# A change to a kernel

A Trainium2 kernel in raw Bass. Each change is traced through the code before it is run; then its result is given, and at the end why.

## The inputs

From the reference program:

~~~python
D_MODEL = 1024
BATCH = 1
SEQ = 512
DEPTH = 1
GRID_W = 64
CTX_LEN = 256
N_HEADS = 8
N_KV_HEADS = 2
HEAD_DIM = 64
GQA_GROUP = N_HEADS // N_KV_HEADS
ATT_WIDTH = N_HEADS * HEAD_DIM
KV_WIDTH = N_KV_HEADS * HEAD_DIM
CONV_WIDTH = D_MODEL - ATT_WIDTH
CONV_GROUPS = 8
CONV_K = 3
WINDOW = 128
BLOCK = 128
ROPE_THETA = 10000.0
N_EXPERTS = 16
EC_CAPACITY_FACTOR = 2
D_EXPERT = 1024
EPS = 1e-6
IN_WIDTH = ATT_WIDTH + 2 * KV_WIDTH + 3 * CONV_WIDTH
SPLIT_POINTS = [ATT_WIDTH, ATT_WIDTH + KV_WIDTH, ATT_WIDTH + 2 * KV_WIDTH,
                ATT_WIDTH + 2 * KV_WIDTH + CONV_WIDTH, ATT_WIDTH + 2 * KV_WIDTH + 2 * CONV_WIDTH]
DEPTH_2 = 2
N_MIXERS = 2
N_POOL_LAYERS = (DEPTH_2 + 1) // 2
N_MLA_LAYERS = DEPTH_2 // 2
POOL_WINDOWS = (2, 4, 8, 16)
N_POOL_GROUPS = len(POOL_WINDOWS)
POOL_GROUP = D_MODEL // N_POOL_GROUPS
N_HEADS_2 = D_MODEL // 128
QK_NOPE = 128
QK_ROPE = 64
QK_HEAD = QK_NOPE + QK_ROPE
V_HEAD = 128
Q_LORA = 3 * D_MODEL // 4
Q_BLOCK = 128
def setup_inputs(seed=0):
    out = dict(first_inputs(seed))
    for name, value in second_inputs(seed + 1).items():
        if name != "x":
            out[name + "_2"] = value
    return out
def setup_inputs(seed=0):
    import zlib
    import numpy as np
    out = dict(_drawn_inputs(seed))
    spreads = {}
    factors = {'ctx': 3.254,
     'b_ada': 4.1,
     'sink': 8.0,
     'g_ffn': 2.806,
     'mla_q_norm_2': 8.0,
     'mla_kv_norm_2': 7.184,
     'mla_q_head_norm_2': 8.0,
     'mla_k_head_norm_2': 8.0}
    for name, (base, spread) in spreads.items():
        noise = np.random.default_rng([zlib.crc32(name.encode()), seed]).standard_normal(out[name].shape)
        drawn = base * np.exp(spread * noise) if base else spread * noise
        out[name] = __import__('jax').numpy.asarray(drawn.astype(out[name].dtype))
    for name, factor in factors.items():
        out[name] = (out[name] * factor).astype(out[name].dtype)
    return out
~~~

## The kernel

This version passes the check below. Parts that the changes do not touch are left out, as marked.

~~~python
from contextlib import ExitStack
import numpy as np
import concourse.bass as bass
from concourse import mybir
F32 = mybir.dt.float32
F32R = mybir.dt.float32r
I32 = mybir.dt.int32
ALU = mybir.AluOpType
ACT = mybir.ActivationFunctionType
AX_X = mybir.AxisListType.X
P = 128
T = 512
C = 256
D = 1024
KD = D // P
H, HD = 8, 64
NB = T // P
E, SLOTS = 16, 64
PAIRS = E // 2
F2 = 2816
KF = F2 // P
HALF_KF = KF // 2
MH, NOPE, ROPE = 8, 128, 64
KQ, KKV = 6, 2
EPS = 1e-6
# ... lines 26 to 32 stand in the diff
          ("kh_nope", 1), ("kh_rope", 1), ("g_final", KD)]
COL, NCOLS = {}, 0
for _n, _k in _names:
    COL[_n] = (NCOLS, _k)
    NCOLS += _k
_tables = [("ident", P), ("turn", P), ("lower", H), ("one_row", 15), ("two_rows", 14), ("slot", SLOTS), ("inv_freq", 1), ("rcount", 15)]
# ... lines 39 to 78 left out
def build(nc, A, out):
    st = ExitStack()
    with st:
        sem_names = []
        def sem(name):
            sem_names.append(name)
            return st.enter_context(nc.semaphore(name))
        base = 16512
        def place(name, shape, dt, at):
            return nc.alloc_sbuf_tensor_at(name, shape, dt, offset=base + at)
        def up(n):
            return (n + 31) // 32 * 32
        KB = 1024
        TILE = T * 4
        X0, HH, HL, G = 0, 16 * KB, 32 * KB, 48 * KB
        ST = G + KF * 2 * TILE
        WH = ST + STAGE * WIDE * 4
        WL = WH + 2 * WIDE * 4
        TM = WL + 2 * WIDE * 4
        CO = TM + 11 * TILE
        x = place("x", [P, KD, T], F32, X0)
        hH = place("hH", [P, KD, T], F32R, HH)
        hL = place("hL", [P, KD, T], F32R, HL)
# ... lines 102 to 105 left out
        rstd = place("rstd", [P, T], F32, TM + TILE)
# ... lines 107 to 109 left out
        sg = place("sg", [P, 2, T], F32, TM + 7 * TILE)
        gf = place("gf", [P, 2, T], F32, TM + 9 * TILE)
        cols = place("cols", [P, NCOLS], F32, CO)
# ... lines 113 to 118 left out
        stat = place("stat", [P, 64], F32, c2 + 544 + 256 + 96)
# ... lines 120 to 127 left out
        accc = place("accc", [P, 2, 1024], F32, G + 48 * KB)
        qT = place("qT", [P, 4, T], F32, G + 56 * KB)
        kT = place("kT", [P, T + C], F32, G + 64 * KB)
        vT = place("vT", [P, T + C], F32, G + 67 * KB)
        V = place("V", [P, 6, P], F32, G + 70 * KB)
        conv = place("conv", [P, 4, T], F32, G + 73 * KB)
# ... lines 134 to 153 stand in the diff
        wr = place("wr", [P, KD, E], F32, TM + 7 * TILE)
        gH = place("gH", [P, KF, T], F32R, G)
        gL = place("gL", [P, KF, T], F32R, G + KF * TILE)
        s1 = place("s1", [P, 2, T], F32, G)
        s2 = place("s2", [P, 2, T], F32, G + 2 * TILE)
        hp = place("hp", [P, KD, T], F32, G + 4 * TILE)
# ... lines 160 to 183 left out
        pb = [st.enter_context(nc.psum_tensor(f"pb{i}", [P, 512], F32)) for i in range(8)]
        def col(name, k=0):
            return cols[:, COL[name][0] + k:COL[name][0] + k + 1]
        def tab(name, n=None):
            a, k = TAB[name]
            return tabs[:, a:a + (n or k)]
        small_loaded, x_loaded, ctx_loaded = sem("small_loaded"), sem("x_loaded"), sem("ctx_loaded")
        ones_set = sem("ones_set")
        ada_landed = [sem(f"ada_landed{i}") for i in range(4)]
        cond_ready, adac_added, ada_added = sem("cond_ready"), sem("adac_added"), sem("ada_added")
        mod_summed, mod_ready, gain_ready = sem("mod_summed"), sem("mod_ready"), sem("gain_ready")
        strip_landed = [sem(f"strip_landed{i}") for i in range(STAGE)]
        strip_hi, strip_lo, strip_used = sem("strip_hi"), sem("strip_lo"), sem("strip_used")
# ... lines 197 to 202 stand in the diff
        turned, rope_part, rope_done = sem("turned"), sem("rope_part"), sem("rope_done")
        v_turned, v_ready, conv_part = sem("v_turned"), sem("v_ready"), sem("conv_part")
        cat_hi, cat_lo = sem("cat_hi"), sem("cat_lo")
        scored, row_max, masked, bias_ready = sem("scored"), sem("row_max"), sem("masked"), sem("bias_ready")
# ... lines 207 to 216 stand in the diff
        xsT_act, xsT_dve, sil_done, hid_done = sem("xsT_act"), sem("xsT_dve"), sem("sil_done"), sem("hid_done")
        hid_turned, hidT_act, hidT_dve = sem("hid_turned"), sem("hidT_act"), sem("hidT_dve")
        y_act, y_dve, scattered, x_added = sem("y_act"), sem("y_dve"), sem("scattered"), sem("x_added")
        pool_step, wide_step, x_pooled = sem("pool_step"), sem("wide_step"), sem("x_pooled")
        pos_loaded, mask_loaded, angle, sines = sem("pos_loaded"), sem("mask_loaded"), sem("angle"), sem("sines")
        hq_sq, hq_summed, hq_std, hq_rstd, hq_out = sem("hq_sq"), sem("hq_summed"), sem("hq_std"), sem("hq_rstd"), sem("hq_out")
        kr_cleared, gained, select_loaded, spread = sem("kr_cleared"), sem("gained"), sem("select_loaded"), sem("spread")
        out_stored = sem("out_stored")
        W_IN, W_OUT, FFN1A = 0, 18, 26
# ... lines 226 to 249 left out
        T_MOUT = T_MV + 8
        T_FFN2B = T_MOUT + KD
        NCTX, NX, NH2, NFIN, N1A, NMA, N2A, N1B, NMB, NQL, NKL, N2B = range(12)
        KT = [KD] * 9 + [KQ, KKV, KD]
# ... lines 254 to 263 stand in the diff
        UNITS = [(n, a, j) for n in range(NB) for a in range(4) for j in range(2)]
        def keys(n):
            return max(0, n - 1) * P, min(NB, n + 2) * P
        def block_at(u):
            return u // 8 if 0 <= u < len(UNITS) and u % 8 == 7 else None
        GAIN = {N1A: "ffn1a", NMA: "mixa", N2A: "ffn2a", N1B: "ffn1b", NMB: "mixb", N2B: "ffn2b"}
# ... lines 270 to 272 left out
        def count(it, before, per, n):
            return before * per + n if it is None else it * per + (before * per + n)
        def bank(tile):
            return 2 * (tile % 2)
        def shifted(n, it, by=4):
            return n if it is None else it * by + n
        S2 = (0, 1, 6, 7)
        LAG = 3
        POOL_ORDER = (3, 0, 1, 2)
        ROT_AT = {1: 0, 3: 1, 4: 2, 5: 3, 6: 4}
        def b_units(u):
# ... lines 284 to 289 stand in the diff
        @block.sync
        def _(sp):
            sp.dma_start(cols[:, :], A["cols"]).then_inc(small_loaded, 16)
            sp.dma_start(tabs[:, :], A["tabs"]).then_inc(small_loaded, 16)
            sp.dma_start(ctx[:, :, :], A["ctx"].rearrange("p (k t) -> p k t", k=KD)).then_inc(ctx_loaded, 16)
            sp.dma_start(x[:, :, :], A["x"].rearrange("p (k t) -> p k t", k=KD)).then_inc(x_loaded, 16)
            sp.dma_start(rope[:, :, :], A["rope"].rearrange("p (k t) -> p k t", k=2)).then_inc(small_loaded, 16)
            sp.dma_start(window[:, :], A["window"]).then_inc(small_loaded, 16)
            def ada(a):
                if a >= 4:
                    sp.wait_ge(ada_added, a - 3)
                sp.dma_start(adaw[:, a % 4, :], A["w_ada"][(a % 8) * P:(a % 8) * P + P, (a // 8) * 1024:(a // 8) * 1024 + 1024])\
                  .then_inc(ada_landed[a % 4], 16)
            def strip(n, src, it=None):
                if n >= STAGE:
                    sp.wait_ge(strip_lo, shifted(n - STAGE + 1, it))
                sp.dma_start(stage[:, n % STAGE, 0:width[n]], src).then_inc(strip_landed[n % STAGE], 16)
            def ffn_tiles(n0, f, it):
                for j in range(2):
                    g = j if it is None else it * 2 + j
                    strip(n0 + 2 * j, A["gate"][f][g], it)
                    strip(n0 + 2 * j + 1, A["up"][f][g], it)
# ... lines 312 to 326 left out
            for n in range(8):
                strip(W_OUT + n, A["w_out"][n])
                if n == 3:
                    sp.wait_ge(rope_done, 5)
# ... lines 331 to 352 stand in the diff
            ffn(FFN2A, 1)
            ffn(FFN1B, 2)
            for n in range(9):
                strip(M_IN + n, A["mla_in"][n])
            sp.wait_ge(strip_used, M_IN)
            sp.dma_start(posi[:, :], A["positions"]).then_inc(pos_loaded, 16)
            sp.dma_start(select[:, :, :], A["select"].rearrange("h (k p) -> h k p", p=P)).then_inc(select_loaded, 16)
# ... lines 360 to 363 left out
            sp.wait_ge(h_lo, LO0[N2B])
            sp.dma_start(cmask[:, :], A["causal"]).then_inc(mask_loaded, 16)
# ... lines 366 to 368 left out
            sp.wait_ge(out_taken, T_FFN2B + KF + KD)
            sp.dma_start(out, x[:, :, :].rearrange("p k t -> p (k t)")).then_inc(out_stored, 16)
            sp.wait_ge(out_stored, 16)
# ... lines 372 to 388 left out
        def _(act):
            def hi(n, it=None):
                if n >= N_STRIPS:
                    return
                landed = 16 * (n // STAGE + 1)
                act.wait_ge(strip_landed[n % STAGE], shifted(landed, it, 16))
                if n >= 2:
                    act.wait_ge(strip_used, shifted(n - 1, it))
                act.activation(wH[:, n % 2, 0:width[n]], stage[:, n % STAGE, 0:width[n]], ACT.Copy).then_inc(strip_hi, 1)
            def square(q, k, src, seen=None):
                if SS0[q] + k >= 2:
                    act.wait_ge(ssq_done, SS0[q] + (k if k >= 2 else 0))
                act.activation(sq[:, (SQ0[q] + k) % 2, 0:WID[q]], src, ACT.Square).then_inc(sq_done, 1)
# ... lines 402 to 408 left out
            def norm_hi(q, dst, shift=None):
                for k in range(KT[q]):
                    act.wait_ge(h_raw, RAW0[q] + k + 1)
# ... lines 412 to 416 left out
                    ins.then_inc(h_hi, 1)
            def prepare(q, k, src, gain, it=None):
                g = k if it is None else it * 2 + k
                act.wait_ge(ssq_done, shifted(SS0[q] + k, it, 2) if k or it is not None else SS0[q])
                act.activation(sq[:, (SQ0[q] + k) % 2, :], src[:, g, :], ACT.Square).then_inc(sq_done, 1)
                a = COL[gain][0]
                scale = cols[:, a + k:a + k + 1] if it is None else cols[:, bass.ds(it * 2 + (a + k), 1)]
                dst = (nH if q == NQL else hH)[:, g, :]
                act.activation(dst, src[:, g, :], ACT.Copy, scale=scale).then_inc(h_hi, 1)
            def ffn(n0, t0, f, q):
                def inner(tile, it):
                    act.wait_ge(gate_ready, shifted(f * KF + tile + 1, it, 2))
                    act.activation(sg[:, tile % 2, :], hraw[:, tile % 2, :], ACT.Silu).then_inc(silu_done, 1)
# ... lines 430 to 444 stand in the diff
                def added(m, it):
                    act.wait_ge(out_taken, shifted(t0 + KF + m + 1, it, 2))
                    if FOLDED[q1]:
                        prepare(q1, m, x, GAIN[q1], it)
                    else:
                        act.wait_ge(ssq_done, shifted(SS0[q1] + m, it, 2) if m or it is not None else SS0[q1])
# ... lines 451 to 465 left out
            act.activation(stat[:, 0:16], cols[:, 0:16], ACT.Silu).then_inc(cond_ready, 1)
# ... lines 467 to 490 left out
            def att_exp(u):
# ... lines 492 to 495 left out
                act.activation(p, p, ACT.Exp, bias=stat[:, 16 + u % 4:17 + u % 4], scale=SCALE1,
                               accum_out=stat[:, 20 + u % 4:21 + u % 4]).then_inc(exp_done, 1)
            def att_turned(u):
# ... lines 499 to 502 left out
                act.activation(PT[:, j, 0:4, a * P:(a + 1) * P],
                               pb[4 + 2 * (u % 2)][:, :].rearrange("p (k q) -> p k q", k=4), ACT.Copy).then_inc(pt_act, 1)
# ... lines 505 to 508 left out
            for u in range(len(UNITS) + LAG + 2):
                if u < len(UNITS):
                    att_context(u)
                if 1 <= u <= len(UNITS):
                    att_exp(u - 1)
                if 0 <= u - LAG < len(UNITS):
                    att_turned(u - LAG)
                if block_at(u - LAG - 2) is not None:
# ... lines 517 to 523 stand in the diff
                    else:
                        square(q, s, x[:, s, :])
            residual_squares(W_OUT, T_OUT, NH2)
            root(NH2, D)
            act.wait_ge(mod_ready, 6)
            norm_hi(NH2, h2, shift=24)
            for k in range(KD):
# ... lines 531 to 533 left out
                act.activation(h2t[:, tt, for_half * 512:(for_half + 1) * 512], pb[for_half][:, :], ACT.Copy).then_inc(h2t_ready, 1)
                if k == 1:
                    act.wait_ge(lmax, 2)
                    for i in range(NB):
                        act.activation(af[:, i, :], pb[4][:, i * E:(i + 1) * E], ACT.Exp, bias=stat[:, 4 + i:5 + i], scale=1.0,
                                       accum_out=stat[:, 8 + i:9 + i]).then_inc(aff_exp, 1)
            def tokens_out(it, p):
                act.wait_ge(gathered, count(it, p, 2, 1))
                act.activation(xs[:, 0:512], pb[6][:, :], ACT.Copy).then_inc(xs_act, 1)
            def tokens_turned(it, p):
                act.wait_ge(xs_turned, count(it, p, 2, 1))
                act.activation(xsT[:, 0:4, :], pb[2][:, :].rearrange("p (k s) -> p k s", k=4), ACT.Copy).then_inc(xsT_act, 1)
            def silu(it, p):
                act.wait_ge(exp_used, count(it, p, 24, 16))
                for half in range(2):
                    act.activation(sil[:, half * 512:(half + 1) * 512], pb[half][:, :], ACT.Silu).then_inc(sil_done, 1)
            def hidden_turned(it, p):
                act.wait_ge(hid_turned, count(it, p, 2, 1))
                act.activation(hidT[:, 0:4, :], pb[0][:, :].rearrange("p (k s) -> p k s", k=4), ACT.Copy).then_inc(hidT_act, 1)
            def expert_out(it, p):
                act.wait_ge(exp_used, count(it, p, 24, 24))
                act.activation(xs[:, 0:512], pb[4][:, :], ACT.Copy).then_inc(y_act, 1)
                act.wait_ge(pg_turned, count(it, p, 1, 1))
                act.activation(pickgT[:, :], pb[6][:, :], ACT.Copy).then_inc(pgT_ready, 1)
            tokens_out(None, 0)
            tokens_turned(None, 0)
            with act.Fori(0, PAIRS - 1) as i:
                silu(i, 0)
                tokens_out(i, 1)
                hidden_turned(i, 0)
                tokens_turned(i, 1)
                expert_out(i, 0)
# ... lines 566 to 578 stand in the diff
                hi(POOL + n + 2)
            act.wait_ge(strip_used, POOL + 4)
            for m in range(KD):
                act.wait_ge(x_pooled, m + 1)
                prepare(N2A, m, x, "ffn2a")
# ... lines 584 to 662 left out
        def _(pe):
# ... lines 664 to 670 left out
            def norm_sum(q):
                pe.wait_ge(ssq_done, SS0[q] + KT[q] + 1)
                if q:
                    pe.wait_ge(std_done, q)
                else:
                    pe.wait_ge(ones_set, 2)
                pe.matmul(pb[6][:, 0:WID[q]], ones[:, :], ssq[:, 0:WID[q]], start=True, stop=True).then_inc(norm_summed, 1)
# ... lines 678 to 744 left out
            def att_turn(u):
                tiles = len(kv_tiles[UNITS[u][0]])
# ... lines 747 to 752 left out
                for k in range(tiles):
                    dst = pb[4 + 2 * (u % 2)][:, k * P:(k + 1) * P] if k < 4 else pb[5][:, 0:P]
                    mm = pe.transpose(dst, prob[:, u % 4, k * P:(k + 1) * P], tab("ident"))
                mm.then_inc(p_turned, 1)
            def att_values(n):
# ... lines 758 to 764 left out
                tiles = len(kv_tiles[n])
# ... lines 766 to 776 left out
                    att_values(block_at(u - LAG - 1))
            pe.wait_ge(cat_lo, 4)
            pe.wait_ge(att_lo, NB)
            for s in range(KD):
# ... lines 781 to 797 stand in the diff
                        mm = pe.transpose(pb[5][0:E, i * P:(i + 1) * P], af[:, i, :], tab("ident"))
                    mm.then_inc(aff_turned, 1)
            pe.wait_ge(top_step, 20)
            for i in range(NB):
                mm = pe.transpose(pb[5][:, i * E:(i + 1) * E], pos[:, i * P:(i + 1) * P], tab("ident", E)[0:E, :])
            mm.then_inc(pos_turned, 1)
            pe.wait_ge(h2t_ready, 8)
            def gather(it, p):
                pe.wait_ge(pick_ready, count(it, p, 1, 1))
# ... lines 807 to 811 left out
            def turn_tokens(it, p):
                for half, copied in enumerate((xs_act, xs_dve)):
                    pe.wait_ge(copied, count(it, p, 1, 1))
# ... lines 815 to 818 left out
            def scatter(it, p, k):
                if k == 0:
                    pe.wait_ge(pgT_ready, count(it, p, 1, 1))
                    pe.wait_ge(y_act, count(it, p, 1, 1))
                if k == 4:
                    pe.wait_ge(y_dve, count(it, p, 1, 1))
                if k >= 2:
                    pe.wait_ge(x_added, count(it, p, KD, k - 1))
                pe.matmul(pb[7 - k % 2][:, :], xs[:, k * P:(k + 1) * P], pickgT[:, :], start=True, stop=True).then_inc(scattered, 1)
            def gate_up(it, p):
                for k in range(KD):
                    if k == 0:
                        pe.wait_ge(xsT_act, count(it, p, 1, 1))
# ... lines 832 to 842 stand in the diff
                        scatter(it, p - 1, 2 * k - 4)
                        scatter(it, p - 1, 2 * k - 3)
            def turn_hidden(it, p):
                for half in range(2):
                    pe.wait_ge(hid_done, count(it, p, 2, half + 1))
                    for k in range(4):
                        c = (4 * half + k) * P
                        mm = pe.transpose(pb[half][:, k * P:(k + 1) * P], hid[:, c:c + P], tab("ident"))
                    mm.then_inc(hid_turned, 1)
            def down(it, p):
                for k in range(8):
                    if k == 0:
                        pe.wait_ge(hidT_act, count(it, p, 1, 1))
# ... lines 856 to 866 stand in the diff
                for k in range(NB):
                    mm = pe.transpose(pb[6][:, k * P:(k + 1) * P], pickg[:, k, :], tab("ident"))
                mm.then_inc(pg_turned, 1)
            gather(None, 0)
            turn_tokens(None, 0)
            gate_up(None, 0)
            with pe.Fori(0, PAIRS - 1) as i:
# ... lines 874 to 877 left out
                gate_up(i, 1)
                pe.wait_ge(x_added, count(i, 0, KD, KD))
            turn_hidden(None, PAIRS - 1)
            down(None, PAIRS - 1)
# ... lines 882 to 887 stand in the diff
                        pe.wait_ge(strip_lo, shifted(n + 1, it))
                        if part == 0:
# ... lines 890 to 896 stand in the diff
                    t = t0 + KF + m
                    for half in range(2):
                        n = n0 + 2 * KF + 2 * m + half
                        pe.wait_ge(strip_lo, shifted(n + 1, it))
                        pe.wait_ge(g_lo, f * KF + HALF_KF * (half + 1))
                        if half == 0:
                            pe.wait_ge(out_taken, shifted(t - 1, it, 2))
                        for k in range(HALF_KF):
                            g = half * HALF_KF + k
# ... lines 906 to 920 stand in the diff
                    j = 2 * n + m
                    whole(POOL + n, T_POOL + j, 2, hH[:, 2 * g:2 * g + 2, :], hL[:, 2 * g:2 * g + 2, :],
                          lows_of=LO0[NMA] + 6 if j == 0 else None, c0=2 * m * P, used=(m == 1), at=j % 4)
                if n == 0:
                    norm_sum(NMA)
# ... lines 926 to 933 left out
            def turn(r, src):
# ... lines 935 to 937 left out
                pe.matmul(pb[6 + r % 2][:, :], tab("turn"), src, start=True, stop=True).then_inc(turned, 1)
# ... lines 939 to 1034 left out
        def _(dve):
            def lo(n, it=None):
                if n >= N_STRIPS:
                    return
                dve.wait_ge(strip_hi, shifted(n + 1, it))
                w = width[n]
                dve.tensor_tensor(wL[:, n % 2, 0:w], stage[:, n % STAGE, 0:w], wH[:, n % 2, 0:w], ALU.subtract).then_inc(strip_lo, 1)
# ... lines 1042 to 1045 left out
            def add(q, k, it=None):
                dve.wait_ge(sq_done, shifted(SQ0[q] + k + 1, it, 2))
                dve.wait_ge(ssq_done, shifted(SS0[q] + k + 1, it, 2))
                w = WID[q]
                dve.tensor_tensor(ssq[:, 0:w], ssq[:, 0:w], sq[:, (SQ0[q] + k) % 2, 0:w], ALU.add).then_inc(ssq_done, 1)
# ... lines 1051 to 1072 left out
            def lowered(q, k, src, gain, it=None):
                g = k if it is None else it * 2 + k
                a = COL[gain][0]
                scale = cols[:, a + k:a + k + 1] if it is None else cols[:, bass.ds(it * 2 + (a + k), 1)]
                high, low = (nH, nL) if q == NQL else (hH, hL)
                dve.wait_ge(h_hi, shifted(HI0[q] + k + 1, it, 2))
                dve.scalar_tensor_tensor(out=low[:, g, :], in0=src[:, g, :], scalar=scale, in1=high[:, g, :],
                                         op0=ALU.mult, op1=ALU.subtract).then_inc(h_lo, 1)
# ... lines 1081 to 1136 left out
            for s in range(18):
# ... lines 1138 to 1143 left out
                if s < 2:
                    dst = (kT, vT)[s]
# ... lines 1146 to 1201 left out
            def scale_probs(v, p):
# ... lines 1203 to 1205 left out
                dve.tensor_scalar(p, p, stat[:, 24 + v % 4:25 + v % 4], None, ALU.mult).then_inc(p_ready, 1)
# ... lines 1207 to 1213 left out
            def att_low(n):
                dve.wait_ge(att_hi, n + 1)
                dve.tensor_tensor(catL[:, 0:4, n * P:(n + 1) * P], pb[7][:, :].rearrange("p (k q) -> p k q", k=4),
                                  catH[:, 0:4, n * P:(n + 1) * P], ALU.subtract).then_inc(att_lo, 1)
# ... lines 1218 to 1223 left out
                if 0 <= u - LAG < len(UNITS):
                    att_fifth(u - LAG)
                if block_at(u - LAG - 2) is not None:
                    att_low(block_at(u - LAG - 2))
# ... lines 1228 to 1234 stand in the diff
                       .then_inc(out_taken, 1)
                    if s:
                        add(q, s - 1)
                        if after:
                            lowered(q, s - 1, x, after)
                add(q, KD - 1)
                if after:
                    lowered(q, KD - 1, x, after)
# ... lines 1243 to 1248 stand in the diff
            dve.wait_ge(lmax, 1)
            dve.tensor_scalar(stat[:, 4:8], stat[:, 0:4], -1.0, None, ALU.mult).then_inc(lmax, 1)
            dve.wait_ge(aff_exp, 4)
            dve.reciprocal(stat[:, 12:16], stat[:, 8:12]).then_inc(lmax, 1)
            dve.wait_ge(lmax, 3)
            for i in range(NB):
                dve.tensor_scalar(af[:, i, :], af[:, i, :], stat[:, 12 + i:13 + i], None, ALU.mult).then_inc(aff_ready, 1)
            dve.wait_ge(aff_turned, 1)
            dve.tensor_copy(work[:, 0, :], pb[5][0:E, :]).then_inc(top_step, 1)
            for r in range(SLOTS // 8):
                dve.wait_ge(top_step, 2 * r + 1)
                dve.max(top[:, r, :], work[:, r % 2, :]).then_inc(top_step, 1)
                dve.wait_ge(top_step, 2 * r + 2)
                dve.match_replace(work[:, (r + 1) % 2, :], top[:, r, :], work[:, r % 2, :], -1.0).then_inc(top_step, 1)
            dve.wait_ge(top_step, 17)
            dve.tensor_scalar(work[:, 1, :], work[:, 0, :], 0.0, None, ALU.is_lt).then_inc(top_step, 1)
            dve.wait_ge(top_step, 18)
            dve.tensor_tensor_scan(afT[:, :], work[:, 1, :], work[:, 1, :], 0.0, ALU.add, ALU.max).then_inc(top_step, 1)
            dve.wait_ge(top_step, 19)
            dve.tensor_tensor(pos[:, :], afT[:, :], work[:, 1, :], ALU.mult).then_inc(top_step, 1)
# ... lines 1269 to 1275 stand in the diff
                        e = slice(2 * p + j, 2 * p + j + 1) if it is None else bass.ds(it * 2 + (2 * p + j), 1)
                        o = (pickg if weighted else pick)[:, k, 64 * j:64 * j + 64]
                        if weighted:
                            ins = dve.tensor_scalar(o, tab("slot"), posT[:, k, e], af[:, k, e], ALU.is_equal, ALU.mult)
                        else:
                            ins = dve.tensor_scalar(o, tab("slot"), posT[:, k, e], None, ALU.is_equal)
                ins.then_inc(pickg_ready if weighted else pick_ready, 1)
            def tokens_out(it, p):
                dve.wait_ge(gathered, count(it, p, 2, 2))
                dve.tensor_copy(xs[:, 512:1024], pb[7][:, :]).then_inc(xs_dve, 1)
            def tokens_turned(it, p):
                dve.wait_ge(xs_turned, count(it, p, 2, 2))
                dve.tensor_copy(xsT[:, 4:8, :], pb[3][:, :].rearrange("p (k s) -> p k s", k=4)).then_inc(xsT_dve, 1)
            def hidden(it, p):
                for half in range(2):
                    dve.wait_ge(sil_done, count(it, p, 2, half + 1))
                    c = half * 512
                    dve.tensor_tensor(hid[:, c:c + 512], sil[:, c:c + 512], pb[2 + half][:, :], ALU.mult).then_inc(hid_done, 1)
# ... lines 1294 to 1306 stand in the diff
            with dve.Fori(0, PAIRS - 1) as i:
                dve.wait_ge(gathered, count(i, 0, 2, 2))
                picks(i, 1, False)
                hidden(i, 0)
                tokens_out(i, 1)
                hidden_turned(i, 0)
                tokens_turned(i, 1)
                picks(i, 0, True)
                expert_out(i, 0)
# ... lines 1316 to 1336 stand in the diff
                    b, s, c = bank(t0 + tile), tile % 2, f * KF + tile
                    dve.tensor_tensor(hraw[:, s, :], pb[b][:, :], rstd[:, :], ALU.mult).then_inc(gate_ready, 1)
                    dve.wait_ge(strip_lo, shifted(n0 + 2 * tile + 3, it))
                    dve.tensor_tensor(gf[:, s, :], pb[b + 1][:, :], rstd[:, :], ALU.mult).then_inc(out_taken, 1)
                    dve.wait_ge(out_taken, shifted(t0 + tile + 1, it, 2))
                    dve.wait_ge(silu_done, shifted(c + 1, it, 2))
                    dve.tensor_tensor(gf[:, s, :], gf[:, s, :], sg[:, s, :], ALU.mult).then_inc(g_raw, 1)
# ... lines 1344 to 1359 stand in the diff
                if q1 < 12:
                    clear(q1)
                def outer(m, it):
                    dve.wait_ge(strip_used, shifted(d0 + 2 * m + 2, it))
                    g = m if it is None else it * 2 + m
                    dve.scalar_tensor_tensor(out=x[:, g, :], in0=pb[bank(t0 + KF + m)][:, :], scalar=0.5, in1=x[:, g, :],
                                             op0=ALU.mult, op1=ALU.add).then_inc(out_taken, 1)
# ... lines 1367 to 1497 left out
            for s in range(12):
# ... lines 1499 to 1504 left out
                dst = qr[:, s, :] if s < 4 else qn[:, s - 4, :]
# ... lines 1506 to 1558 left out
def kernel(**inputs):
# ... lines 1560 to 1591 left out
    experts = _np.concatenate([_np.stack(by_tile[:2], 2).reshape(PAIRS, 16, P, 2, 1024), by_tile[2]], 1)
# ... lines 1593 to 1641 left out
~~~

## The check

Each version is built for the chip and then run in the instruction-level simulator with its race detector on. The run must end, and the outputs must be finite and agree with the reference within bounds. A version can fail by a data race, a semaphore race, a deadlock, NaN or inf, wrong values, a read of memory that it has not written, or a refusal by the build. The simulator fills memory that was never written with NaN and refuses most reads of bytes that still belong to an earlier tile.

## Change 1, to the kernel above

~~~diff
--- before.py
+++ after.py
@@ -26,7 +26,7 @@
 MASKED = -1e30
 STAGE = 4
 WIDE = HALF_KF * P
-RING = 16
+RING = 12
 _names = [("c", KD), ("cctx", KD), ("b_ada", 48), ("g_mix", KD), ("g_ffn", KD), ("conv_w", 12), ("sink", H),
           ("ffn1a", KD), ("ffn2a", KD), ("ffn1b", KD), ("ffn2b", KD), ("mixa", KD), ("mixb", KD),
           ("pool_scale", KD), ("q_norm", KQ), ("kv_norm", KKV), ("qh_nope", 1), ("qh_rope", 1),
@@ -134,20 +134,20 @@
         rope = place("rope", [P, 2, T], F32, G + 81 * KB)
         window = place("window", [P, 3 * P], F32, G + 85 * KB)
         catH, catL = hH, hL
-        ring = place("ring", [P, RING, 1024], F32, G)
+        ring = place("ring", [P, 2 * RING, 1024], F32, G + 24 * KB)
         h2 = place("h2", [P, KD, T], F32, HH)
         h2t = place("h2t", [P, NB, D], F32, HL)
-        pos = place("pos", [E, T], F32, G + 64 * KB)
-        afT = place("afT", [E, T], F32, G + 66 * KB)
-        work = place("work", [E, 2, T], F32, G + 68 * KB)
-        xs = place("xs", [P, D], F32, G + 64 * KB)
-        xsT = place("xsT", [P, KD, P], F32, G + 68 * KB)
-        sil = place("sil", [P, 1024], F32, G + 72 * KB)
-        hid = place("hid", [P, 1024], F32, G + 76 * KB)
-        hidT = place("hidT", [P, 8, P], F32, G + 80 * KB)
-        pick = place("pick", [P, NB, P], F32, G + 84 * KB)
-        pickg = place("pickg", [P, NB, P], F32, G + 86 * KB)
-        pickgT = place("pickgT", [P, T], F32, TM + 3 * TILE)
+        pos = place("pos", [E, T], F32, G)
+        afT = place("afT", [E, T], F32, G + 2 * KB)
+        work = place("work", [E, 2, T], F32, G + 4 * KB)
+        xs = place("xs", [P, D], F32, G)
+        xsT = place("xsT", [P, KD, P], F32, G + 4 * KB)
+        sil = place("sil", [P, 1024], F32, G + 8 * KB)
+        hid = place("hid", [P, 1024], F32, G + 12 * KB)
+        hidT = place("hidT", [P, 8, P], F32, G + 16 * KB)
+        pick = place("pick", [P, NB, P], F32, G + 20 * KB)
+        pickg = place("pickg", [P, NB, P], F32, G + 22 * KB)
+        pickgT = place("pickgT", [P, T], F32, TM + 9 * TILE)
         af = place("af", [P, NB, E], F32, TM + 4 * TILE)
         posT = place("posT", [P, NB, E], F32, TM + 4 * TILE + 256)
         top = place("top", [E, 8, 8], F32, TM + 4 * TILE + 512)
@@ -197,6 +197,7 @@
         out_taken = sem("out_taken")
         sq_done, ssq_done, norm_summed = sem("sq_done"), sem("ssq_done"), sem("norm_summed")
         std_done, rstd_done = sem("std_done"), sem("rstd_done")
+        x_normed, rstd_both = sem("x_normed"), sem("rstd_both")
         h_raw, h_hi, h_lo = sem("h_raw"), sem("h_hi"), sem("h_lo")
         gate_ready, g_raw = sem("gate_ready"), sem("g_raw")
         silu_done, g_hi, g_lo = sem("silu_done"), sem("g_hi"), sem("g_lo")
@@ -207,10 +208,11 @@
         ctx_copied, exp_done, inv_ready, p_ready = sem("ctx_copied"), sem("exp_done"), sem("inv_ready"), sem("p_ready")
         p_turned, pt_act, pt_dve, pv_done = sem("p_turned"), sem("pt_act"), sem("pt_dve"), sem("pv_done")
         att_hi, att_lo = sem("att_hi"), sem("att_lo")
+        logits_summed, logits_copied = sem("logits_summed"), sem("logits_copied")
         wr_loaded, logits_done, lmax, aff_exp, aff_ready = sem("wr_loaded"), sem("logits_done"), sem("lmax"), sem("aff_exp"), sem("aff_ready")
         aff_turned, top_step, pos_turned, posT_ready = sem("aff_turned"), sem("top_step"), sem("pos_turned"), sem("posT_ready")
         h2_turned, h2t_ready = sem("h2_turned"), sem("h2t_ready")
-        exp_landed = [sem(f"exp_landed{i}") for i in range(RING // 2)]
+        exp_landed = [sem(f"exp_landed{i}") for i in range(RING)]
         exp_used = sem("exp_used")
         pick_ready, pickg_ready, pg_turned, pgT_ready = sem("pick_ready"), sem("pickg_ready"), sem("pg_turned"), sem("pgT_ready")
         gathered, xs_act, xs_dve, xs_turned = sem("gathered"), sem("xs_act"), sem("xs_dve"), sem("xs_turned")
@@ -254,10 +256,10 @@
         WID = [C] + [T] * 11
         SQ0 = [sum(KT[:q]) for q in range(12)]
         SS0 = [sum(KT[:q]) + q for q in range(12)]
-        IS_SPLIT = [q not in (NH2, NFIN) for q in range(12)]
-        FOLDED = [q in (N1A, NMA, N2A, N1B, NMB, NQL, N2B) for q in range(12)]
+        IS_SPLIT = [q not in (NH2, N1A) for q in range(12)]
+        FOLDED = [q in (NFIN, N1A, NMA, N2A, N1B, NMB, NQL, N2B) for q in range(12)]
         RAW0 = [sum(k for r, k in enumerate(KT[:q]) if not FOLDED[r]) for q in range(12)]
-        HI0 = [sum(k for r, k in enumerate(KT[:q]) if r != NFIN) for q in range(12)]
+        HI0 = [sum(k for r, k in enumerate(KT[:q]) if r != N1A) for q in range(12)]
         LO0 = [sum(k for r, k in enumerate(KT[:q]) if IS_SPLIT[r]) for q in range(12)]
         SCALE1 = float(HD) ** -0.5
         SCALE2 = float(NOPE + ROPE) ** -0.5
@@ -284,6 +286,8 @@
             return min(max(u - 8, 0), 16)
         rstd_of = [sg[:, 0, :]] + [rstd[:, :]] * 11
         rstd_of[NQL] = rstd_q[:, :]
+        rstd_of[NFIN] = sg[:, 0, :]
+        both_gains = stat[:, 56:64]
         kv_tiles = {n: [4, 5] + list(range(keys(n)[0] // P, keys(n)[1] // P)) for n in range(NB)}
         ffns = [(FFN1A, T_FFN1A, 0, N1A), (FFN2A, T_FFN2A, 1, N2A), (FFN1B, T_FFN1B, 2, N1B), (FFN2B, T_FFN2B, 3, N2B)]
         block = st.enter_context(nc.Block())
@@ -331,22 +335,27 @@
                     sp.wait_ge(cat_lo, 4)
                     sp.dma_start(wr[:, :, :], A["w_router"].rearrange("p (k e) -> p k e", k=KD)).then_inc(wr_loaded, 16)
             def experts(d, it):
-                w = 2 * (d % 8)
-                sp.dma_start(ring[:, w:w + 2, :], A["experts"][it, d].rearrange("p (e f) -> p e f", e=2)).then_inc(exp_landed[d % 8], 16)
+                w = 2 * (d % RING)
+                sp.dma_start(ring[:, w:w + 2, :], A["experts"][it, d].rearrange("p (e f) -> p e f", e=2)).then_inc(exp_landed[d % RING], 16)
             sp.wait_ge(pv_done, NB)
             sp.wait_ge(pt_act, 32)
             sp.wait_ge(att_lo, NB)
             sp.wait_ge(cat_lo, 4)
             for d in range(8):
                 experts(d, 0)
-            ffn_tiles(FFN1A, 0, None)
+            sp.wait_ge(strip_lo, FFN1A)
+            sp.wait_ge(strip_used, FFN1A)
+            for d in range(8, RING):
+                experts(d, 0)
             with sp.Fori(0, PAIRS - 1) as i:
                 for d in range(24):
                     sp.wait_ge(exp_used, i * 24 + (d + 1))
-                    experts((d + 8) % 24, i + (d + 8) // 24)
-            for d in range(16):
+                    experts((d + RING) % 24, i + (d + RING) // 24)
+            for d in range(24 - RING):
                 sp.wait_ge(exp_used, (PAIRS - 1) * 24 + d + 1)
-                experts(d + 8, PAIRS - 1)
+                experts(d + RING, PAIRS - 1)
+            sp.wait_ge(exp_used, PAIRS * 24)
+            ffn_tiles(FFN1A, 0, None)
             ffn(FFN1A, 0, start=1)
             for n in range(4):
                 strip(POOL + n, A["pool_w"][n])
@@ -430,15 +439,18 @@
                     act.wait_ge(g_raw, shifted(f * KF + tile + 1, it, 2))
                     dst = gH[:, tile, :] if it is None else gH[:, it * 2 + tile, :]
                     act.activation(dst, gf[:, tile % 2, :], ACT.Copy).then_inc(g_hi, 1)
-                def tiles(e, it):
-                    hi(n0 + e + 2, it)
-                    hi(n0 + e + 3, it)
+                def tiles(e, it, split=0):
+                    if not split:
+                        hi(n0 + e + 2, it)
+                        hi(n0 + e + 3, it)
                     inner(e // 2, it)
                     hi(n0 + e + 4, it)
                     hi(n0 + e + 5, it)
                     inner(e // 2 + 1, it)
                 root(q, D)
-                with act.Fori(0, KF // 2 - 1) as i:
+                if f == 0:
+                    tiles(0, None, split=2)
+                with act.Fori(1 if f == 0 else 0, KF // 2 - 1) as i:
                     tiles(0, i)
                 tiles(2 * KF - 4, None)
                 d0, q1 = n0 + 2 * KF, q + 1
@@ -517,7 +529,8 @@
                     att_out(block_at(u - LAG - 2))
             def residual_squares(n0, t0, q, gain=None):
                 for s in range(KD):
-                    hi(n0 + s + 2)
+                    if n0 + s + 2 != FFN1A and n0 + s + 1 != FFN1A:
+                        hi(n0 + s + 2)
                     act.wait_ge(out_taken, t0 + s + 1)
                     if gain:
                         prepare(q, s, x, gain)
@@ -566,13 +579,20 @@
             silu(None, PAIRS - 1)
             hidden_turned(None, PAIRS - 1)
             expert_out(None, PAIRS - 1)
+            hi(FFN1A)
+            hi(FFN1A + 1)
+            act.wait_ge(gain_ready, 6)
             for k in range(KD):
-                act.wait_ge(x_added, 64)
+                act.wait_ge(x_added, (PAIRS - 1) * KD + k + 1)
                 square(NFIN, k, x[:, k, :])
+                act.activation(hH[:, k, :], x[:, k, :], ACT.Copy, scale=both_gains[:, k:k + 1]).then_inc(h_hi, 1)
+            hi(FFN1A + 2)
             root(NFIN, D)
             for k in range(KD):
-                act.wait_ge(h_raw, RAW0[NFIN] + k + 1)
-                prepare(N1A, k, x, "ffn1a")
+                act.wait_ge(x_normed, k + 1)
+                square(N1A, k, x[:, k, :])
+                if k == 5:
+                    hi(FFN1A + 3)
             ffn(*ffns[0])
             root(NMA, D)
             for n in range(4):
@@ -781,17 +801,21 @@
                 whole(W_OUT + s, T_OUT + s, KD, catH, catL)
             norm_sum(NH2)
             pe.wait_ge(wr_loaded, 16)
-            pe.wait_ge(h_hi, HI0[NH2] + KD)
-            for i in range(NB):
-                for k in range(KD):
-                    mm = pe.matmul(pb[4][:, i * E:(i + 1) * E], h2[:, k, i * P:(i + 1) * P], wr[:, k, :], start=(k == 0), stop=(k == KD - 1))
-            mm.then_inc(logits_done, 1)
+            for k in range(KD):
+                pe.wait_ge(h_hi, HI0[NH2] + k + 1)
+                mm = pe.matmul(pb[5][0:E, :], wr[:, k, :], h2[:, k, :], start=(k == 0), stop=(k == KD - 1))
+            mm.then_inc(logits_summed, 1)
             for m in range(8):
                 if m >= 2:
                     pe.wait_ge(h2t_ready, m - 1)
                 for i in range(4):
                     mm = pe.transpose(pb[m % 2][:, i * P:(i + 1) * P], h2[:, 4 * (m % 2) + i, (m // 2) * P:(m // 2 + 1) * P], tab("ident"))
                 mm.then_inc(h2_turned, 1)
+                if m == 0:
+                    pe.wait_ge(logits_copied, 1)
+                    for i in range(NB):
+                        mm = pe.transpose(pb[4][:, i * E:(i + 1) * E], afT[:, i * P:(i + 1) * P], tab("ident", E)[0:E, :])
+                    mm.then_inc(logits_done, 1)
                 if m == 3:
                     pe.wait_ge(aff_ready, NB)
                     for i in range(NB):
@@ -832,11 +856,11 @@
                         pe.wait_ge(xsT_dve, count(it, p, 1, 1))
                     for g in range(2):
                         d = 2 * k + g
-                        pe.wait_ge(exp_landed[d % 8], count(it, p, 48, 16 * (d // 8 + 1)))
+                        pe.wait_ge(exp_landed[d % RING], count(it, p, 16 * 24 // RING, 16 * (d // RING + 1)))
                         for half in range(2):
                             for j in range(2):
                                 mm = pe.matmul(pb[2 * g + half][64 * j:64 * j + 64, :], xsT[:, k, 64 * j:64 * j + 64],
-                                               ring[:, 2 * (d % 8) + j, half * 512:(half + 1) * 512],
+                                               ring[:, 2 * (d % RING) + j, half * 512:(half + 1) * 512],
                                                start=(k == 0), stop=(k == KD - 1))
                         mm.then_inc(exp_used, 1)
                     if it is not None and 2 <= k < 6:
@@ -856,11 +880,11 @@
                     if k == 4:
                         pe.wait_ge(hidT_dve, count(it, p, 1, 1))
                     d = 16 + k
-                    pe.wait_ge(exp_landed[d % 8], count(it, p, 48, 16 * (d // 8 + 1)))
+                    pe.wait_ge(exp_landed[d % RING], count(it, p, 16 * 24 // RING, 16 * (d // RING + 1)))
                     for half in range(2):
                         for j in range(2):
                             mm = pe.matmul(pb[4 + half][64 * j:64 * j + 64, :], hidT[:, k, 64 * j:64 * j + 64],
-                                           ring[:, 2 * (d % 8) + j, half * 512:(half + 1) * 512],
+                                           ring[:, 2 * (d % RING) + j, half * 512:(half + 1) * 512],
                                            start=(k == 0), stop=(k == 7))
                     mm.then_inc(exp_used, 1)
                 pe.wait_ge(pickg_ready, count(it, p, 1, 1))
@@ -882,6 +906,7 @@
             for k in range(KD):
                 scatter(None, PAIRS - 1, k)
             def ffn(n0, t0, f, q):
+                lows = LO0[NFIN if f == 0 else q]
                 def inner(tile, it, waits):
                     for part in range(2):
                         n = n0 + 2 * tile + part
@@ -890,7 +915,7 @@
                             pe.wait_ge(out_taken, shifted(t0 + tile - 1, it, 2))
                         for k in range(KD):
                             if waits and part == 0:
-                                pe.wait_ge(h_lo, LO0[q] + k + 1)
+                                pe.wait_ge(h_lo, lows + k + 1)
                             mm = three(pb[bank(t0 + tile) + part][:, :], weights(n, k * P), (hH[:, k, :], hL[:, k, :]), k == 0, k == KD - 1)
                         mm.then_inc(strip_used, 1)
                 def outer(m, it):
@@ -906,15 +931,16 @@
                             mm = three(pb[bank(t)][:, :], weights(n, k * P), (gH[:, g, :], gL[:, g, :]), g == 0, g == KF - 1)
                         mm.then_inc(strip_used, 1)
                 inner(0, None, True)
-                norm_sum(q)
+                norm_sum(NFIN if f == 0 else q)
                 inner(1, None, False)
+                if f == 0:
+                    norm_sum(q)
                 with pe.Fori(0, KF // 2 - 1) as i:
                     inner(2, i, False)
                     inner(3, i, False)
                 with pe.Fori(0, KD // 2) as i:
                     outer(0, i)
                     outer(1, i)
-            norm_sum(NFIN)
             ffn(*ffns[0])
             for n, g in enumerate(POOL_ORDER):
                 for m in range(2):
@@ -1228,7 +1254,8 @@
             def residual(n0, t0, q, gain, after=None):
                 clear(q)
                 for s in range(KD):
-                    lo(n0 + s + 2)
+                    if n0 + s + 2 != FFN1A and n0 + s + 1 != FFN1A:
+                        lo(n0 + s + 2)
                     dve.wait_ge(strip_used, n0 + s + 1)
                     ps = pb[bank(t0 + s)][:, :]
                     dve.scalar_tensor_tensor(out=x[:, s, :], in0=ps, scalar=gain(s), in1=x[:, s, :], op0=ALU.mult, op1=ALU.add)\
@@ -1243,6 +1270,8 @@
             residual(W_OUT, T_OUT, NH2, lambda m: mod[:, 16 + m:17 + m])
             invert(NH2)
             norm_low(NH2, x, lambda k: gain1[:, 16 + k:17 + k], None, None)
+            dve.wait_ge(logits_summed, 1)
+            dve.tensor_copy(afT[:, :], pb[5][0:E, :]).then_inc(logits_copied, 1)
             dve.wait_ge(logits_done, 1)
             logits = pb[4][:, 0:NB * E].rearrange("p (i e) -> p i e", i=NB)
             dve.tensor_reduce(stat[:, 0:4], logits, AX_X, ALU.max).then_inc(lmax, 1)
@@ -1269,7 +1298,8 @@
             dve.wait_ge(pos_turned, 1)
             dve.tensor_copy(posT[:, :, :], pb[5][:, 0:NB * E].rearrange("p (i e) -> p i e", i=NB)).then_inc(posT_ready, 1)
             dve.wait_ge(posT_ready, 1)
-            dve.wait_ge(ssq_done, SS0[NFIN])
+            dve.tensor_tensor(both_gains, cols[:, COL["g_final"][0]:COL["g_final"][0] + KD],
+                              cols[:, COL["ffn1a"][0]:COL["ffn1a"][0] + KD], ALU.mult).then_inc(gain_ready, 1)
             def picks(it, p, weighted):
                 for k in range(NB):
                     for j in range(2):
@@ -1294,13 +1324,21 @@
             def hidden_turned(it, p):
                 dve.wait_ge(hid_turned, count(it, p, 2, 2))
                 dve.tensor_copy(hidT[:, 4:8, :], pb[1][:, :].rearrange("p (k s) -> p k s", k=4)).then_inc(hidT_dve, 1)
-            def expert_out(it, p):
+            def expert_out(it, p, each=None):
                 dve.wait_ge(exp_used, count(it, p, 24, 24))
                 dve.tensor_copy(xs[:, 512:1024], pb[5][:, :]).then_inc(y_dve, 1)
                 for k in range(KD):
                     dve.wait_ge(scattered, count(it, p, KD, k + 1))
                     dve.scalar_tensor_tensor(out=x[:, k, :], in0=pb[7 - k % 2][:, :], scalar=mod[:, 40 + k:41 + k], in1=x[:, k, :],
                                              op0=ALU.mult, op1=ALU.add).then_inc(x_added, 1)
+                    if each:
+                        if k == 2:
+                            lo(FFN1A)
+                            lo(FFN1A + 1)
+                        if k:
+                            each(k - 1)
+                if each:
+                    each(KD - 1)
             picks(None, 0, False)
             tokens_out(None, 0)
             tokens_turned(None, 0)
@@ -1316,21 +1354,26 @@
             hidden(None, PAIRS - 1)
             hidden_turned(None, PAIRS - 1)
             picks(None, PAIRS - 1, True)
-            expert_out(None, PAIRS - 1)
-            def plain(q, dst, gain):
-                dve.wait_ge(rstd_done, q + 1)
-                for k in range(KD):
-                    dve.scalar_tensor_tensor(out=dst[:, k, :], in0=x[:, k, :], scalar=gain(k), in1=rstd_of[q][:, :],
-                                             op0=ALU.mult, op1=ALU.mult).then_inc(h_raw, 1)
             clear(NFIN)
-            for k in range(KD):
+            def both(k):
                 add(NFIN, k)
+                dve.wait_ge(h_hi, HI0[NFIN] + k + 1)
+                dve.scalar_tensor_tensor(out=hL[:, k, :], in0=x[:, k, :], scalar=both_gains[:, k:k + 1], in1=hH[:, k, :],
+                                         op0=ALU.mult, op1=ALU.subtract).then_inc(h_lo, 1)
+            expert_out(None, PAIRS - 1, each=both)
+            lo(FFN1A + 2)
             invert(NFIN)
-            plain(NFIN, x, lambda k: col("g_final", k))
+            dve.wait_ge(rstd_done, NFIN + 1)
+            dve.wait_ge(h_lo, LO0[NFIN] + KD)
             clear(N1A)
             for k in range(KD):
-                add(N1A, k)
-                lowered(N1A, k, x, "ffn1a")
+                dve.scalar_tensor_tensor(out=x[:, k, :], in0=x[:, k, :], scalar=col("g_final", k), in1=rstd_of[NFIN],
+                                         op0=ALU.mult, op1=ALU.mult).then_inc(x_normed, 1)
+                if k:
+                    add(N1A, k - 1)
+                if k == 6:
+                    lo(FFN1A + 3)
+            add(N1A, KD - 1)
             def ffn(n0, t0, f, q):
                 def inner(tile, it):
                     dve.wait_ge(strip_used, shifted(n0 + 2 * tile + 2, it))
@@ -1344,16 +1387,21 @@
                     dve.wait_ge(g_hi, shifted(c + 1, it, 2))
                     g = tile if it is None else it * 2 + tile
                     dve.tensor_tensor(gL[:, g, :], gf[:, s, :], gH[:, g, :], ALU.subtract).then_inc(g_lo, 1)
-                def tiles(e, it):
-                    lo(n0 + e + 2, it)
-                    lo(n0 + e + 3, it)
+                def tiles(e, it, split=0):
+                    if not split:
+                        lo(n0 + e + 2, it)
+                        lo(n0 + e + 3, it)
                     inner(e // 2, it)
                     lo(n0 + e + 4, it)
                     lo(n0 + e + 5, it)
                     inner(e // 2 + 1, it)
                 invert(q)
                 dve.wait_ge(rstd_done, q + 1)
-                with dve.Fori(0, KF // 2 - 1) as i:
+                if f == 0:
+                    dve.tensor_tensor(rstd[:, :], rstd[:, :], rstd_of[NFIN], ALU.mult).then_inc(rstd_both, 1)
+                    dve.wait_ge(rstd_both, 1)
+                    tiles(0, None, split=2)
+                with dve.Fori(1 if f == 0 else 0, KF // 2 - 1) as i:
                     tiles(0, i)
                 tiles(2 * KF - 4, None)
                 d0, q1 = n0 + 2 * KF, q + 1
~~~

### Trace

1. The diff in order.
 - `RING` goes from 16 to 12, now counting slot pairs. `ring` is 24 rows at G+24 KB. The `pos`…`pickg` buffers move to G+0..24 KB and `pickgT` to TM+9·TILE (`gf`).
 - New semaphores are `x_normed`, `rstd_both`, `logits_summed` and `logits_copied`; `exp_landed` grows to 12.
 - `IS_SPLIT`, `FOLDED` and `HI0` swap the roles of NFIN and N1A. `rstd_of[NFIN]` is `sg[:, 0, :]`; `both_gains` is `stat[:, 56:64]`.
 - Sync: a deeper ring, with the first FFN1A strips after the experts.
 - ACT and DVE: FFN1A strips 26..29 are split at new places; NFIN and N1A are fused.
 - PE: logits go to `pb[5]` and are transposed to `pb[4]`; ring indices change and the norm sums move.

2. Ring bytes. `ring` covers G+24 KB to G+120 KB. ST is G+88 KB (22·2·2 KB), `stage` is 4·1408·4 = 22 KB, so WH is G+110 KB and WL is G+121 KB. Slots 0..7 fill G+24..88 KB; slots 8..11 cover `stage` and most of `wH`, and stop 1 KB short of `wL`. Could a DMA land on live strips? `sp.wait_ge(strip_lo, FFN1A)` means 26 strips were subtracted, each after its `strip_hi`, so both readers of `stage` are done. `sp.wait_ge(strip_used, FFN1A)` means PE finished with `wH`. This closes.

3. Slots 0..7 now also cover G+64..88 KB: `kT`, `vT`, `V`, `conv`, `rope`, `window`. `pv_done` NB covers keys and values, `cat_lo` 4 covers `conv`, `rope_done` 5 was awaited earlier on the same queue, and `pt_act` 32 follows every exponential and hence the masking. `att_lo` NB follows every `att_fifth` on DVE. The printed names are covered; buffers in the left-out lines 120 to 127 cannot be placed.

4. Expert counts. Each slot is loaded twice per pair, so `16 * 24 // RING` is 32. For d=0 the wait is 16, d=12 gives 32, and pair 1's d=0 gives 48. Sync reloads slot d%12 after `exp_used` i·24+d+1 with tile (d+12)%24 of pair i+(d+12)//24: trip 0, d=11 loads tile 23; d=12 loads pair 1's tile 0. The tail issues tiles 12..23 of pair 7. Each slot has one DMA in flight, so its 16 cannot be met by another. The counts hold.

5. Back to strips. `sp.wait_ge(exp_used, PAIRS * 24)` precedes strips 26..29, so no strip overwrites a ring row that PE still reads, and `hi(FFN1A)` waits for the landing before writing `wH`. The residual loops skip s=6 (18+6+2=26) and s=7 (18+7+1=26), exactly strips 26 and 27, on both ACT and DVE. Order is preserved.

6. Logits. PE waits `HI0[NH2] + k + 1` per k and accumulates `pb[5][0:E, :]`, a 512-column fp32 bank with 16 output partitions, legal by the Trainium skill's one-bank rule. DVE waits `logits_summed`, copies to `afT`; PE waits `logits_copied`, transposes into `pb[4]`, then increments `logits_done`. Can this wedge? ACT copies `pb[0]` and `pb[1]` before waiting `lmax` 2; PE reaches m=1 without `h2t_ready`. No cycle. `pb[5]` is rewritten only after `aff_ready`, which follows DVE's copy. `afT` is overwritten by the scan only after `top_step` 18.

7. NFIN start. ACT runs `hi(26)`, `hi(27)`, then waits `gain_ready` 6. DVE adds one `gain_ready` before `picks`; the earlier five would be in left-out lines and cannot be counted here. With five, the value is exact. For k, ACT waits `x_added` 56+k+1, squares, and writes `hH`. `hH` shares bytes with `h2`, whose last readers are the finished transposes; `hL` shares bytes with `h2t`, whose last gather precedes the last scatter.

8. Does the interleaving in `expert_out` deadlock? PE's scatter k waits for `x_added` k-1. DVE at k=1 adds `x_added` then runs `both(0)`, which needs ACT's square 0. ACT needs only strips 26 and 27 landed, and `exp_used` 192 is already met by `down`. At k=2 DVE's `lo(26)`, `lo(27)` need `strip_hi` 27 and 28, issued by ACT before its loop. No cycle. The square buffer near TM+3·TILE might have met `pickgT`; that is why the move to `gf` matters, and `gf` is next written by FFN1A.

9. Counts. HI0[NFIN]=24, eight increments, and N1A adds none; HI0[NMA]=32. LO0[NFIN]=16, matching `lows`; LO0[N1A]=LO0[NMA]=24. No `h_raw` increments remain for NFIN, and `FOLDED` removes them from RAW0.

10. The next handshakes. PE's `inner(0)` uses strips 26 and 27 with `h_lo` 17..24, then `norm_sum(NFIN)` in `pb[6]` after `ssq_done`, hence after every scatter was read. ACT's `hi(28)` waits `strip_used` 27, which needs only `both(7)`. `root(NFIN)` follows. DVE waits `rstd_done` 4 and `h_lo`, then overwrites `x`; ACT's reads ended, since `sq_done` and `h_hi` were awaited. ACT's k=5 `hi(29)` needs `strip_used` 28; DVE's k=6 `lo(29)` comes after x_normed 7 and needs square 5 only. PE's `inner(1)` needs `strip_lo` 30, then `norm_sum(N1A)` waits `std_done` 4. All are reachable.

11. Combined scale. `rstd` is multiplied by `sg[:, 0, :]` before `tiles(0, None, split=2)`, and `rstd_both` is awaited. ACT's `Silu` overwrites `sg` only after `gate_ready`, later on DVE. `hH` holds x·g_final·ffn1a, so the product matches two successive norms. `wr`, under `sg`, was read before. Tiles: the peeled 0 and 1, trips 1..9 for 2..19, then 20 and 21, with PE's trip 0 at 2 and 3. The strips agree.

12. DVE's removed `ssq_done` wait is covered by `clear`'s wait on `norm_summed`, and `both_gains` reaches DVE through ACT's `h_hi`. Same-engine reads are ordered.

13. Forecast. No printed line fails. The riskiest access is the ring over `stage` and `wH`, closed by `strip_lo`/`strip_used` 26 and `exp_used` 192. What remains are the unseen `gain_ready` count and the unseen users of `stat[:, 56:64]`. A pass is expected.

Verdict before the run: it passes the check (chance of passing: 80 in 100).

### Result

The version passed the check.

## Why change 1 passed

A near version failed with a data race:

~~~text
RaceCondition: Single-core race (core 0)
WRITE(sq_58) without proper synchronization with prior op READ(pickgT_97) which is PE instruction #2098, but this WRITE is only synchronized with PE instructions through #2095.
Prior Instruction I-4463 :  PE Matmult wait:S[x_added]>=58 out=[dt.float32@pb6_set:[[512, 128], [1, 512]]] in=[dt.float32@pickgT_97_set:[[512, 128], [1, 512]], dt.float32@xs_90_set+384:[[1024, 128], [1, 128]]] start_tensor_calc=True stop_tensor_calc=True tile_size=(128, 128) tile_position=(0, 0)  update:S[scattered]++1
[cut]
~~~

From that version to this one:

~~~diff
--- before.py
+++ after.py
@@ -148,5 +148,5 @@
         pick = place("pick", [P, NB, P], F32, G + 20 * KB)
         pickg = place("pickg", [P, NB, P], F32, G + 22 * KB)
-        pickgT = place("pickgT", [P, T], F32, TM + 3 * TILE)
+        pickgT = place("pickgT", [P, T], F32, TM + 9 * TILE)
         af = place("af", [P, NB, E], F32, TM + 4 * TILE)
         posT = place("posT", [P, NB, E], F32, TM + 4 * TILE + 256)
~~~

The easiest place to break is the early start of the NFIN squares. Before the change, ACT waited `act.wait_ge(x_added, 64)`, so every scatter had finished reading `pickgT` before `sq` was written. Now it waits `(PAIRS - 1) * KD + k + 1`, which is 57 for k=0, while later scatters still read `pickgT`.

The near version kept `pickgT` at TM+3·TILE. Its message names a write of `sq` against a PE matmul that reads `pickgT`, with wait `x_added>=58`, `xs` offset 384 and `pb6`. That is scatter k=3 of the last pair: 56+3-1=58, 3·128=384, `pb[7 - 3 % 2]`. The write is ordered only through #2095. Three instructions earlier is likely scatter 0, so the write is likely `square(NFIN, 0, ...)`. The line placing `sq` is not printed; that the two buffers share bytes is shown by the message.

The passing line is `pickgT = place(..., TM + 9 * TILE)`, the first half of `gf`. In the printed lines `gf` is next written by DVE in FFN1A's `inner`. DVE has by then waited `scattered` for k=7 in `expert_out`, so every read of `pickgT` precedes that write.

The deciding rule, from the message: a write by one engine must be synchronised with another engine's earlier read of the same bytes.

On a chip. No chip run of this version is shown, and a pass in the simulator leaves that open.

The trace in hindsight. Step 8 decided it, naming `sq` against `pickgT`, but as a guess ("near TM+3·TILE might have met") because the `sq` placement is left out. It named FFN1A as the next writer of `gf` but not DVE's `scattered` waits that put that write after the reads, and step 13 ranked the ring as riskier.

False in step 1: `FOLDED` does not swap NFIN and N1A; it adds NFIN and keeps N1A. False in step 8: "ACT needs only strips 26 and 27 landed". ACT also waits `gain_ready` 6, `strip_used` 25 and 26, `x_added` and `ssq_done`.

False in step 10: "`strip_used` 27, which needs only `both(7)`". PE also waits `strip_lo` 27 and `out_taken`. Also "needs square 5 only": `lo(29)` waits `strip_hi` 30, so it needs `hi(29)` too.

Step 7's five earlier `gain_ready` increments rested on left-out lines; the pass shows the count reaches 6. Step 3's unseen buffers raised no report. Step 12's "Same-engine reads are ordered" is too wide: the Trainium skill's page "VectorE: DVE Perf Modes" reports stale values when VectorE reads what its preceding instruction wrote with no semaphore between them. Here `gain_ready` and ACT's `h_hi` order `both_gains`.

To carry over. When a wait for a whole loop, such as `x_added` 64, is relaxed to one per step, check every buffer the early writer fills against buffers the remaining steps still read, by address as well as by name.
